# A change to a kernel

A Trainium2 kernel in raw Bass. Each change is traced through the code before it is run; then its result is given, and at the end why.

## The inputs

From the reference program:

~~~python
D_MODEL = 1024
BATCH = 1
SEQ = 128
DEPTH = 2
DEC_BATCH = 1
DEC_SEQ = 128
PAST_LEN = 128
GRID_W = 64
N_HEADS = 16
HEAD_DIM = D_MODEL // N_HEADS
D_DECAY_LORA = 64
D_AAA_LORA = 64
D_GATE_LORA = 128
GN_EPS = 64e-5
RMS_EPS = 1e-6
WIN_H = 8
WIN_W = 16
Q_COLS = 16
K_SPAN = Q_COLS + WIN_W
D_FF = 2816
N_EXPERTS = 8
TOP_K = 2
D_FF_EXPERT = 2816
ATTN_SCALE = HEAD_DIM ** -0.5
kernel_name = 'hybrid_rwkv7_natten_flow_step'
~~~

The reference program's inputs, by name, type and shape:

~~~text
x_prompt: float32 [1, 128, 1024]
x_sample: float32 [1, 128, 1024]
state_l0: float32 [1, 2, 16, 64, 64]
cache_k_l1: float32 [1, 16, 128, 64]
cache_v_l1: float32 [1, 16, 128, 64]
c: float32 [1, 1024]
c_ctx: float32 [1024]
l0_mod_w: float32 [1024, 6144]
l0_mod_b: float32 [6144]
l0_norm_mix_pre: float32 [1024]
l0_norm_mix_post: float32 [1024]
l0_norm_ffn_pre: float32 [1024]
l0_norm_ffn_post: float32 [1024]
l0_mu: float32 [6, 1024]
l0_wr: float32 [1024, 1024]
l0_wk: float32 [1024, 1024]
l0_wv: float32 [1024, 1024]
l0_wo: float32 [1024, 1024]
l0_w0: float32 [2, 1024]
l0_w1: float32 [2, 1024, 64]
l0_w2: float32 [2, 64, 1024]
l0_a0: float32 [2, 1024]
l0_a1: float32 [2, 1024, 64]
l0_a2: float32 [2, 64, 1024]
l0_g1: float32 [1024, 128]
l0_g2: float32 [128, 1024]
l0_k_k: float32 [1024]
l0_k_a: float32 [1024]
l0_r_k: float32 [16, 64]
l0_lnx_w: float32 [1024]
l0_lnx_b: float32 [1024]
l0_ffn_wg: float32 [1024, 2816]
l0_ffn_wu: float32 [1024, 2816]
l0_ffn_wd: float32 [2816, 1024]
l1_mod_w: float32 [1024, 6144]
l1_mod_b: float32 [6144]
l1_norm_mix_pre: float32 [1024]
l1_norm_mix_post: float32 [1024]
l1_norm_ffn_pre: float32 [1024]
l1_norm_ffn_post: float32 [1024]
l1_wqkv: float32 [1024, 3072]
l1_wo: float32 [1024, 1024]
l1_rpb: float32 [16, 15, 31]
l1_router_w: float32 [1024, 8]
l1_router_b: float32 [8]
l1_exp_wg: float32 [8, 1024, 2816]
l1_exp_wu: float32 [8, 1024, 2816]
l1_exp_wd: float32 [8, 2816, 1024]
~~~

## The kernel

This version passes the check below. Parts that the changes do not touch are left out, as marked.

~~~python
from contextlib import ExitStack
import concourse.bass as bass
import numpy as np
from concourse import mybir
F32 = mybir.dt.float32
F32R = mybir.dt.float32r
I32 = mybir.dt.int32
ALU = mybir.AluOpType
ACT = mybir.ActivationFunctionType
AX = mybir.AxisListType.X
P = 128
D = 1024
H = 16
N = D // H
T = 128
G = 2
TT = G * T
C = D // P
FF = 2816
FB = 2 * P
NS = FF // FB
# ... lines 22 to 25 left out
SLOTS = P
NOVER = (TT * 2) // (SLOTS + 1)
NJ = NE + NOVER + 1
DECAY = float(np.exp(-0.5))
# ... lines 30 to 34 left out
FFN_LOADS = 3 * NS
MOD_LOADS = 6 * D * C // LOAD
MOD_TILES = 6 * D // 512
BLK = 3 * D
# ... lines 39 to 41 left out
START = {"mod1": 3, "ffn": (3 + MOD_LOADS) % RING, "exp": 3}
UNITS = {"ffn": 0, "exp": 2 * FFN_LOADS}
EARLY = 4
MW = 32
def slot(phase, m):
# ... lines 47 to 61 left out
for _n, _w in [("ident", P), ("ones", P), ("heads", P),
               ("seen", 2 * 2 * P), ("pair", 2 * N), ("level", 2 * 5 * N), ("eye", N),
               ("window", P), ("slot", P), ("expert", NE), ("expert_rank", NE),
# ... lines 65 to 68 left out
def shape_constants():
# ... lines 70 to 84 left out
    k["slot"] = t + 0 * s
# ... lines 86 to 91 left out
        self.eng, self.sem, self.before, self.n, self.lead = eng, sem, 0, 0, 0
# ... lines 93 to 96 left out
    def enter(self, i, per):
        self.before, self.n, self.per = self.before + self.n, 0, per
        self.lead = self.before + i * per
    def leave(self, turns):
        if self.n != self.per:
            raise ValueError(f"the loop has {self.n} steps, not {self.per}")
        self.before += turns * self.per
        self.n, self.lead = 0, self.before
STEPS_DVE_MIX = 16
STEPS_ACT_MIX = 6
STEPS_POOL_MIX = 22
STEPS_DVE_ATT = 4
STEPS_DVE_JOB = 1
def build(nc, a):
    with ExitStack() as ctx:
        def sb(name, cols, dt=F32):
            return ctx.enter_context(nc.sbuf_tensor(name, [P, cols], dt))[:, :]
        def sem(name):
# ... lines 115 to 122 stand in the diff
            MIX = mix_area[:, :]
        HI = sb("HI", NBUF * UNIT, F32R).rearrange("p (n x) -> p n x", n=NBUF)
        LO = sb("LO", NBUF * UNIT, F32R).rearrange("p (n x) -> p n x", n=NBUF)
        XHI = sb("XHI", C * TT, F32R).rearrange("p (c t) -> p c t", c=C)
        XLO = sb("XLO", C * TT, F32R).rearrange("p (c t) -> p c t", c=C)
        HHI = sb("HHI", 2 * TT, F32R).rearrange("p (f t) -> p f t", f=2)
        HLO = sb("HLO", 2 * TT, F32R).rearrange("p (f t) -> p f t", f=2)
        MOD = sb("MOD", 2 * 6 * C * G).rearrange("p (l j g) -> p l j g", l=2, g=G)
        COND = sb("COND", C * MW).rearrange("p (c m) -> p c m", m=MW)
        GAIN = sb("GAIN", 4 * 2 * C * G).rearrange("p (l k c g) -> p l k c g", l=2, k=4, g=G)
        RMS = sb("RMS", TT)
        RSTD = RMS
        BIASES = sb("BIASES", 4)
        HID = sb("HID", 3 * TT).rearrange("p (n t) -> p n t", n=3)
        PAIR = sb("PAIR", C * 10).rearrange("p (c n) -> p c n", n=10)
        PS = [ctx.enter_context(nc.psum_tensor(f"PS{i}", [P, 512], F32))[:, :] for i in range(8)]
        def col(name):
            at, w = COLS[name]
            return COL[:, at:at + w]
        def con(name):
            at, w = KCON[name]
            return CON[:, at:at + w]
        IDENT, ONES, HEADS = con("ident"), con("ones"), con("heads")
        SEEN = con("seen").rearrange("p (e k t) -> p e k t", e=2, k=2)
        PAIRT = con("pair").rearrange("p (e t) -> p e t", e=2)
        EYE = con("eye")
        LEVEL = con("level").rearrange("p (e n t) -> p e n t", e=2, n=5)
        def raw_unit(phase, u):
            at = slot(phase, u // 2) * LOAD + u % 2 * UNIT
            return W[:, at:at + UNIT]
        extra = sb("extra", EXTRA)
        areas = {}
        WO1 = W_COLS - C * D
# ... lines 156 to 200 left out
        SFIN = scratch(0, 2 * N)
        XX = W[:, 2 * HALF:2 * HALF + C * TT]
        LORA = W[:, W_COLS - BLK:W_COLS]
        QK = [scratch(1, 2 * TT).rearrange("p (n t) -> p n t", n=2) for _ in range(2)]
        VA = [scratch(1, TT).rearrange("p (g i) -> p g i", g=G) for _ in range(2)]
        BIAS = [scratch(1, 6 * P).rearrange("p (h k) -> p h k", h=2) for _ in range(2)]
        SC = scratch(1, 6 * P).rearrange("p (h k) -> p h k", h=2)
        EX = scratch(1, 6 * P).rearrange("p (h k) -> p h k", h=2)
        PN = scratch(1, 6 * P).rearrange("p (h k) -> p h k", h=2)
        PT = scratch(1, 6 * P).rearrange("p (h k) -> p h k", h=2)
        MX = scratch(1, 4).rearrange("p (h s) -> p h s", h=2)
        NMX = scratch(1, 4).rearrange("p (h s) -> p h s", h=2)
        SUM = scratch(1, 4).rearrange("p (h s) -> p h s", h=2)
        RSUM = scratch(1, 4).rearrange("p (h s) -> p h s", h=2)
        areas[2] = [W_COLS, 0]
        SG = scratch(2, 2 * TT).rearrange("p (g f) -> p g f", g=G)
        HM = scratch(2, 2 * TT).rearrange("p (g f) -> p g f", g=G)
        flat = [b.rearrange("p c t -> p (c t)") for b in B]
# ... lines 219 to 225 stand in the diff
        RT = {n: scratch(2, G * NE).rearrange("p (g e) -> p g e", g=G) for n in names}
        R2 = [scratch(2, G) for _ in range(8)]
        CNT = scratch(2, 4 * NE).rearrange("p (n e) -> p n e", n=4)
        JOBP = scratch(2, G * NJ).rearrange("p (g j) -> p g j", g=G)
        JOBW = scratch(2, G * NJ).rearrange("p (g j) -> p g j", g=G)
# ... lines 231 to 237 stand in the diff
        col_in, con_in, x_in = sem("col_in"), sem("con_in"), sem("x_in")
        slot_full = [sem(f"slot_full{i}") for i in range(RING)]
        pair_full = [sem(f"pair_full{i}") for i in range(2)]
        apair_full = [sem(f"apair_full{i}") for i in range(2)]
        actx_full = [sem(f"actx_full{i}") for i in range(2)]
        wo_full = [sem(f"wo_full{i}") for i in range(2)]
        lora_full = sem("lora_full")
        wo_psum = [sem(f"wo_psum{i}") for i in range(2)]
        wo_sbuf = [sem(f"wo_sbuf{i}") for i in range(2)]
        eps_ready = sem("eps_ready")
        hi_ready, lo_ready, hi_used, lo_used = sem("hi_ready"), sem("lo_ready"), sem("hi_used"), sem("lo_used")
        mod_used, row_sbuf, mod_psum = sem("mod_used"), sem("row_sbuf"), sem("mod_psum")
        xhi_ready, x_split, hm_ready, ht_psum, hhi_ready, hlo_ready = (
            sem("xhi_ready"), sem("x_split"), sem("hm_ready"), sem("ht_psum"), sem("hhi_ready"),
            sem("hlo_ready"))
        yn_sbuf = sem("yn_sbuf")
        cond_ready, mod_ready = sem("cond_ready"), sem("mod_ready")
        sq_ready, sum_ready, root_ready = sem("sq_ready"), sem("sum_ready"), sem("root_ready")
        h_ready, x_ready = sem("h_ready"), sem("x_ready")
        mixed_ready, hid_psum, hid_sbuf = sem("mixed_ready"), sem("hid_psum"), sem("hid_sbuf")
        rkv_psum = sem("rkv_psum")
        prep_psum, prep_act, prep_pool, prep_dve = (sem("prep_psum"), sem("prep_act"), sem("prep_pool"),
                                                    sem("prep_dve"))
        chain_psum = [sem(f"chain_psum{i}") for i in range(2)]
        chain_sbuf = [sem(f"chain_sbuf{i}") for i in range(2)]
        gn_psum, gn_sbuf, gn_root, z_ready = sem("gn_psum"), sem("gn_sbuf"), sem("gn_root"), sem("z_ready")
        state_ready, state_out = sem("state_ready"), sem("state_out")
        gu_psum, sg_ready, yn_psum, yt_psum = sem("gu_psum"), sem("sg_ready"), sem("yn_psum"), sem("yt_psum")
        YT_BANKS = (1, 0, 2, 3)
        qkv_psum, qkv_sbuf, bias_ready = sem("qkv_psum"), sem("qkv_sbuf"), sem("bias_ready")
        kv_out = [sem(f"kv_out{i}") for i in range(2)]
        score_psum, score_ready, exp_ready, prob_ready = (sem("score_psum"), sem("score_ready"),
# ... lines 270 to 277 stand in the diff
        ey_psum, ey_sbuf, scat_psum, scat_acc = sem("ey_psum"), sem("ey_sbuf"), sem("scat_psum"), sem("scat_acc")
        y_out, moe_done = sem("y_out"), sem("moe_done")
        dve_order, last_order, act_order, pool_order = sem("dve_order"), sem("last_order"), sem("act_order"), sem("pool_order")
        gram_psum, gram_sbuf = sem("gram_psum"), sem("gram_sbuf")
        level_psum = [sem(f"level_psum{e}") for e in range(2)]
        level_mask = [sem(f"level_mask{e}") for e in range(2)]
        natural_sbuf = [sem(f"natural_sbuf{e}") for e in range(2)]
        turned_sbuf = [sem(f"turned_sbuf{e}") for e in range(2)]
        HALVES = (slice(0, N), slice(N, P))
        AHEAD = 2
        CH = 3
        rhs_psum, rhs_sbuf = sem("rhs_psum"), sem("rhs_sbuf")
        loads, had = {}, [0] * RING
        for name, n in (("mod0", MOD_LOADS), ("mod1", MOD_LOADS), ("ffn", FFN_LOADS), ("exp", 0)):
            loads[name] = list(had)
            for m in range(n):
                had[slot(name, m)] += 1
        def arrived(eng, phase, m, j=0):
            s = slot(phase, m)
            before = sum(slot(phase, x) == s for x in range(m))
# ... lines 298 to 300 left out
        def down_unit(s, n):
            return 8 + 6 * s + n if s < NS - 1 else 6 * NS - 2 + n
        def wo_tile(l, j, k):
            at = j * D + k * P
            if l == 0 and j >= 6:
                return B[2].rearrange("p c t -> p (c t)")[:, at - 6 * D:at - 6 * D + P]
# ... lines 307 to 310 left out
        def _(sp):
            def load(phase, m, src):
                s = slot(phase, m)
# ... lines 314 to 334 left out
            sp.dma_start(W[:, 0:6 * D], a["w_o"][0, :, 0:6 * D]).then_inc(wo_full[0], 16)
            sp.dma_start(B[2].rearrange("p c t -> p (c t)"), a["w_o"][0, :, 6 * D:8 * D]).then_inc(wo_full[1], 16)
# ... lines 337 to 339 left out
            for m in range(MOD_LOADS):
                if slot("mod1", m) == 0 and m < RING:
# ... lines 342 to 345 left out
            for m in range(FFN_LOADS):
                if m < RING:
                    sp.wait_ge(mod_used, 2 * MOD_LOADS + m - RING + 1)
                else:
                    sp.wait_ge(lo_ready, UNITS["ffn"] + 2 * (m - RING + 1))
                load("ffn", m, a["w_ffn"][m])
            sp.wait_ge(lo_ready, UNITS["exp"])
# ... lines 353 to 356 left out
            weights, context = slice(0, BLK), slice(BLK, HALF)
# ... lines 358 to 370 left out
            def job(j, e, following, first=1):
                for m in range(first, FFN_LOADS + 1):
                    sp.wait_ge(lo_ready, 2 * FFN_LOADS * j + UNITS["exp"] + 2 * (m - RING + 1))
# ... lines 374 to 376 left out
                    load("exp", m, src)
            for m in range(RING):
                if slot("exp", m) == WO1 // LOAD:
                    sp.wait_ge(wo_psum[1], 4)
                load("exp", m, a["w_exp"][0, m])
# ... lines 382 to 387 left out
            job(NE - 1, NE - 1, listed(slice(NE, NE + 1)))
# ... lines 389 to 396 left out
        def _(pe):
# ... lines 398 to 404 left out
            def turn(l, t):
                pe.wait_ge(row_sbuf, MOD_TILES * l + t + 1)
                for f in range(4):
# ... lines 408 to 410 left out
                    last = mm(out, ROW[l][t % 2][:, P * f:P * f + P], con("join"), start=True, stop=True)
                last.then_inc(mod_psum, 1)
            def modulation(l, lo, hi, turned=True):
                for t in range(lo, hi):
                    if MOD_TILES * l + t >= 2:
                        pe.wait_ge(row_sbuf, MOD_TILES * l + t - 1)
                    for half in range(2):
                        m = 2 * t + half
                        arrived(pe, f"mod{l}", m)
                        w = W[:, slot(f"mod{l}", m) * LOAD:(slot(f"mod{l}", m) + 1) * LOAD]
                        for k in range(4):
                            last = mm(PS[6 + t % 2][MW * k:MW * k + MW, :], COND[:, 4 * half + k], w[:, 512 * k:512 * k + 512],
                                      start=(half == 0), stop=(half == 1))
# ... lines 424 to 435 left out
            def norm_sum(n, chunks=range(4)):
                for i, b in enumerate(chunks):
                    norm_part(n, i, b, B[1])
            def project_out(l, src):
                squares = B[1 + l]
# ... lines 441 to 443 left out
                for b in range(4):
                    if b >= 2:
                        pe.wait_ge(wo_sbuf[l], b - 1)
                    for half in range(2):
                        for kc in range(C):
                            last = mm(PS[2 + b % 2][:, TT * half:TT * half + TT], wo_tile(l, 2 * b + half, kc),
# ... lines 450 to 458 left out
            def prep_project(c, r, p, n, half):
                w, w2 = wblock(p)
                if n == 0 and half == 0:
# ... lines 462 to 465 left out
                for kc in range(4 * half, 4 * half + 4):
                    last = mm(out, w[:, n, kc], B[n][:, kc], start=(kc == 0), stop=(kc == C - 1))
                if n == 1 and half == 1:
# ... lines 469 to 472 left out
            def prep_rkv(c, r, p):
                for n in range(3):
                    for half in range(2):
                        prep_project(c, r, p, n, half)
                prep_gate(p)
            def prep_lora(c, p):
                _, w2 = wblock(p)
                pe.wait_ge(prep_act, 4 * c + 1)
                for n in range(2):
                    for e in range(2):
                        rows = slice(N * e, N * e + N)
# ... lines 484 to 504 left out
            def heads(q):
                hl, g = q // 2, q % 2
                return slice(N * hl, N * hl + N), slice(T * g, T * g + T)
# ... lines 508 to 573 left out
            def outputs(c, p):
# ... lines 575 to 589 left out
                for hl in range(2):
                    for e in range(2):
                        rows = slice(N * hl, N * hl + N)
# ... lines 593 to 641 left out
            for n in range(3):
                pe.wait_ge(mixed_ready, n + 1)
                for kc in range(C):
                    last = mm(PS[2 + n][:, 0:TT], w1[:, n, kc], B[n][:, kc], start=(kc == 0), stop=(kc == C - 1))
# ... lines 646 to 669 left out
            project_out(0, HT)
# ... lines 671 to 674 left out
            def gate_up(phase, base, j, s, n, groups):
                def by(parts):
                    def run(w):
                        for g in range(groups):
                            for k in range(2):
                                for i, x in enumerate(parts):
                                    last = mm(PS[2 * (s % 2) + g], x[:, 2 * n + k, T * g:T * g + T],
                                              w[:, 512 * k:512 * k + 512],
                                              start=(n == 0 and k == 0 and i == 0 and len(parts) == 2),
                                              stop=(n == 3 and k == 1 and len(parts) == 1))
                        return last
                    return run
                unit(phase, gu_unit(s, n), j, by((XHI, XLO)), by((XHI,)))
            def turn_hidden(base, s, groups):
                pe.wait_ge(hm_ready, base + s + 1)
                for g in range(groups):
                    for f in range(2):
                        at = T * (groups * f + g)
                        last = nc.tensor.transpose(PS[2 * (s % 2)][:, at:at + T], HM[:, g, P * f:P * f + P], IDENT)
                last.then_inc(ht_psum, 1)
            def down(phase, base, j, s, groups):
                pe.wait_ge(hhi_ready, base + s + 1)
                pe.wait_ge(hlo_ready, base + s + 1)
                for f in range(2):
                    def by(parts):
                        def run(w):
                            for g in range(groups):
                                for half in range(2):
                                    for i, h in enumerate(parts):
                                        last = mm(PS[4 + 2 * g + half], h[:, f, T * g:T * g + T],
                                                  w[:, 512 * half:512 * half + 512],
                                                  start=(s == 0 and f == 0 and i == 0 and len(parts) == 2),
                                                  stop=(s == NS - 1 and f == 1 and len(parts) == 1))
                            return last
                        return run
                    unit(phase, down_unit(s, f), j, by((HHI, HLO)), by((HHI,)))
            def swiglu(phase, base, j, groups, between):
                for s in range(NS):
# ... lines 713 to 719 stand in the diff
                        down(phase, base, j, s - 1, groups)
                turn_hidden(base, NS - 1, groups)
                between()
                down(phase, base, j, NS - 1, groups)
            pe.wait_ge(x_split, 1)
            pe.wait_ge(mod_ready, 3)
            swiglu("ffn", 0, 0, G, lambda: None)
            pe.wait_ge(yn_sbuf, 1)
            for c in range(C):
                for g in range(G):
                    last = nc.tensor.transpose(PS[c // 2][:, TT * (c % 2) + T * g:TT * (c % 2) + T * g + T],
                                               YNAT[:, g, P * c:P * c + P], IDENT)
            last.then_inc(yt_psum, 1)
            norm_sum(4, YT_BANKS)
            norm_sum(5)
            def qkv(c, r, p):
                w = W[:, HALF * p:HALF * p + BLK].rearrange("p (n k m) -> p n k m", n=3, k=C)
                pe.wait_ge(apair_full[p], 16 * (r + 1))
                if not (isinstance(c, int) and c == 0):
                    pe.wait_ge(qkv_sbuf, 2 * c)
                for n in range(2):
                    for kc in range(C):
                        last = mm(PS[0][:, TT * n:TT * n + TT], w[:, n, kc], HT[:, kc],
                                  start=(kc == 0), stop=(kc == C - 1))
                last.then_inc(qkv_psum, 1)
                for g in range(G):
                    for kc in range(C):
                        last = mm(PS[1][:, P * g:P * g + P], HT[:, kc, T * g:T * g + T], w[:, 2, kc],
                                  start=(kc == 0), stop=(kc == C - 1))
                last.then_inc(qkv_psum, 1)
            def scores(c, p):
# ... lines 751 to 755 left out
                for hl in range(2):
                    rows = slice(N * hl, N * hl + N)
# ... lines 758 to 763 left out
            def attend(c, p, r):
# ... lines 765 to 779 left out
                for hl in range(2):
                    rows = slice(N * hl, N * hl + N)
# ... lines 782 to 794 left out
            project_out(1, B[1])
            norm_sum(7)
            pe.wait_ge(h_ready, 4)
            for g in range(G):
                for c in range(C):
                    last = nc.tensor.transpose(PS[2 * g + c // 4][:, P * (c % 4):P * (c % 4) + P],
                                               HT[:, c, T * g:T * g + T], IDENT)
            last.then_inc(hn_psum, 1)
            rw = col("router_w").rearrange("p (c e) -> p c e", c=C)
            for g in range(G):
                for c in range(C):
                    last = mm(PS[4][:, NE * g:NE * g + NE], HT[:, c, T * g:T * g + T], rw[:, c],
                              start=(c == 0), stop=(c == C - 1))
            last.then_inc(logit_psum, 1)
            pe.wait_ge(chosen, 1)
            ch = RT["CH"]
            mm(PS[5][:, 0:NE], SEEN[:, 0, 0], ch[:, 0], start=True, stop=True)
            mm(PS[5][:, NE:2 * NE], ONES, ch[:, 0], start=True, stop=False)
# ... lines 813 to 841 stand in the diff
                                  SELWT, start=True, stop=True)
# ... lines 843 to 848 stand in the diff
            with pe.Fori(0, over) as j:
                job(j + NE)
            norm_sum(8)
        @block.scalar
        def _(act):
            order = Order(act, act_order)
            fn = nc.scalar.activation
            act.dma_start(COL, a["cols"]).then_inc(col_in, 16)
            act.dma_start(XT, a["x"]).then_inc(x_in, 16)
            act.dma_start(CON, a["cons"]).then_inc(con_in, 16)
            act.wait_ge(col_in, 16)
            act.wait_ge(cond_ready, 1)
            fn(COND[:, :, 0:G], col("cond").rearrange("p (c g) -> p c g", g=G), ACT.Silu).then_inc(cond_ready, 1)
            def split(phase, u, j=0):
                at = 2 * FFN_LOADS * j + UNITS[phase] + u
                if u % 2 == 0:
                    arrived(act, phase, u // 2, j)
                if not isinstance(at, int) or at >= NBUF:
                    act.wait_ge(hi_used, at - NBUF + 1)
                    act.wait_ge(lo_ready, at - NBUF + 1)
                fn(HI[:, u % NBUF], raw_unit(phase, u), ACT.Copy).then_inc(hi_ready, 1)
            def rows(l, lo, hi):
                for t in range(lo, hi):
# ... lines 872 to 874 left out
                    fn(ROW[l][t % 2], PS[6 + t % 2], ACT.Copy).then_inc(row_sbuf, 1)
            def square(b, src, dst=B[1]):
                fn(dst[:, 2 * b:2 * b + 2], src, ACT.Square).then_inc(sq_ready, 1)
            def norm_root(n):
# ... lines 879 to 881 left out
                fn(RMS, PS[1][:, 0:TT], ACT.Sqrt, scale=1.0 / D, bias=BIASES[:, 0:1]).then_inc(root_ready, 1)
# ... lines 883 to 888 left out
            def wo_out(l):
                for b in range(4):
                    act.wait_ge(wo_psum[l], b + 1)
                    bank = PS[2 + b % 2].rearrange("p (c t) -> p c t", c=2)
                    square(b, bank, B[1 + l])
                    fn(B[0][:, 2 * b:2 * b + 2], bank, ACT.Copy).then_inc(wo_sbuf[l], 1)
# ... lines 895 to 905 left out
            fn(HID[:, 1], PS[3][:, 0:TT], ACT.Copy).then_inc(hid_sbuf, 1)
# ... lines 907 to 909 left out
            def prep_rkv(c):
# ... lines 911 to 914 left out
                fn(RKV[:, 0:2], PS[4].rearrange("p (n t) -> p n t", n=2), ACT.Copy)
# ... lines 916 to 918 left out
                fn(RKV[:, 2], PS[5][:, 0:TT], ACT.Copy)
                gate = GATE[:, c] if isinstance(c, int) else GATE[:, bass.ds(c, 1)].rearrange("p a t -> p (a t)")
                fn(gate, PS[5][:, TT:2 * TT], ACT.Copy).then_inc(prep_act, 1)
# ... lines 922 to 942 left out
            def right_side(c):
                act.wait_ge(rhs_psum, c + 1)
                for hl in range(2):
                    last = fn(RHSA[:, :, 2 * hl:2 * hl + 2], PS[hl][:, 0:4 * N].rearrange("p (e g i) -> p e g i", e=2, g=2),
                              ACT.Copy)
                last.then_inc(rhs_sbuf, 1)
            def solve0(e, c):
                act.wait_ge(chain_psum[e], CH * c + 1)
                fn(U[e], PS[e][:, 4 * N:8 * N].rearrange("p (q i) -> p q i", q=4), ACT.Copy).then_inc(chain_sbuf[e], 1)
            def solve1(e, c):
                then = HALVES[1 - e]
                act.wait_ge(chain_psum[e], CH * c + 2)
                fn(WU[e][then], PS[e][then, 0:4 * N].rearrange("p (q i) -> p q i", q=4), ACT.Copy)\
                    .then_inc(chain_sbuf[e], 1)
            def outputs(c):
# ... lines 958 to 960 left out
                fn(SFIN, PS[7][:, TT:TT + 2 * N], ACT.Copy).then_inc(state_ready, 1)
                fn(YT, PS[7][:, 0:TT], ACT.Copy).then_inc(gn_sbuf, 1)
# ... lines 963 to 1005 left out
            def swiglu(phase, base, j, groups):
                width = T * groups
                def gate(s):
                    act.wait_ge(lo_used, 2 * FFN_LOADS * j + UNITS[phase] + gu_unit(s, 3) + 1)
                    if not (phase == "ffn" and s == 0):
                        act.wait_ge(hm_ready, base + s)
                    for g in range(groups):
                        last = fn(SG[:, g], PS[2 * (s % 2) + g][:, 0:FB], ACT.Silu)
                    last.then_inc(sg_ready, 1)
                def hidden(s):
                    act.wait_ge(ht_psum, base + s + 1)
                    if s:
                        act.wait_ge(lo_used, 2 * FFN_LOADS * j + UNITS[phase] + down_unit(s - 1, 1) + 1)
                    fn(HHI[:, :, 0:width], PS[2 * (s % 2)][:, 0:2 * width].rearrange("p (f t) -> p f t", f=2),
                       ACT.Copy).then_inc(hhi_ready, 1)
                for s in range(NS):
                    for n in range(4):
                        if phase == "ffn" or gu_unit(s, n) >= AHEAD:
# ... lines 1024 to 1030 left out
                gate(NS - 1)
                for f in range(2):
                    split(phase, down_unit(NS - 1, f), j)
                return hidden
            act.wait_ge(h_ready, 2)
            fn(XHI, HT, ACT.Copy).then_inc(xhi_ready, 1)
            swiglu("ffn", 0, 0, G)(NS - 1)
            act.wait_ge(lo_used, UNITS["exp"])
            for g in range(G):
                for half in range(2):
                    last = fn(YNAT[:, g, 512 * half:512 * half + 512], PS[4 + 2 * g + half], ACT.Copy)
            last.then_inc(yn_sbuf, 1)
            act.wait_ge(yt_psum, 1)
            for b in YT_BANKS:
                bank = PS[b].rearrange("p (c t) -> p c t", c=2)
                fn(B[0][:, 2 * b:2 * b + 2], bank, ACT.Copy)
# ... lines 1047 to 1049 left out
            def attend_in(c, p):
                act.wait_ge(qkv_psum, 2 * c + 1)
                if not isinstance(c, int) or c >= 2:
                    half = (c - p) * 8
                    act.wait_ge(kv_out[p], 2 * half)
                    act.wait_ge(att_psum, c - 1)
                fn(QK[p], PS[0].rearrange("p (n t) -> p n t", n=2), ACT.Copy).then_inc(qkv_sbuf, 1)
                act.wait_ge(qkv_psum, 2 * c + 2)
                fn(VA[p], PS[1][:, 0:TT].rearrange("p (g i) -> p g i", g=G), ACT.Copy).then_inc(qkv_sbuf, 1)
            def attend(c, nxt):
# ... lines 1060 to 1067 left out
                if nxt is not None:
                    attend_in(*nxt)
                act.wait_ge(probT_psum, c + 1)
                if not (isinstance(c, int) and c == 0):
                    act.wait_ge(att_psum, c)
                for hl in range(2):
                    last = fn(PT[:, hl], PS[4 + hl][:, 0:3 * P], ACT.Copy)
                last.then_inc(probT_sbuf, 1)
                act.wait_ge(att_psum, c + 1)
                dst = B[1][:, c] if isinstance(c, int) else B[1][:, bass.ds(c, 1)].rearrange("p a t -> p (a t)")
                fn(dst, PS[6][:, 0:TT], ACT.Copy).then_inc(att_sbuf, 1)
            attend_in(0, 0)
            attend(0, (1, 1))
            with act.Fori(0, 3) as i:
                attend(2 * i + 1, (2 * i + 2, 0))
                attend(2 * i + 2, (2 * i + 3, 1))
            attend(7, None)
            wo_out(1)
# ... lines 1086 to 1106 stand in the diff
                    last = fn(YNAT[:, 0, 512 * half:512 * half + 512], PS[4 + half], ACT.Copy)
                last.then_inc(ey_sbuf, 1)
            gathered(0)
            for u in range(AHEAD):
                split("exp", u)
            with act.Fori(0, NE) as j:
                job(j)
            act.wait_ge(jobs_ready, 1)
            over = act.value_load(JOBI[0:1, NJ:NJ + 1], min_val=0, max_val=NOVER)
            with act.Fori(0, over) as j:
                job(j + NE)
            act.wait_ge(moe_done, 1)
            norm(8, ACC)
        @block.gpsimd
        def _(pool):
            order = Order(pool, pool_order)
            tt = nc.gpsimd.tensor_tensor
            def prep_keys(c, p):
# ... lines 1125 to 1131 left out
            def prep_shift(c):
                pool.wait_ge(prep_dve, 6 * c + 3)
                tt(CUX, CUM, LD, ALU.subtract).then_inc(prep_pool, 1)
# ... lines 1135 to 1174 left out
            def bias(c, r, p):
# ... lines 1176 to 1179 left out
                tt(BIAS[p][:, :, P:2 * P], raw, con("window").unsqueeze(1).to_broadcast([P, 2, P]), ALU.add)\
# ... lines 1181 to 1194 left out
        def _(dve):
            order = Order(dve, dve_order)
            tt, ts, stt = nc.vector.tensor_tensor, nc.vector.tensor_scalar, nc.vector.scalar_tensor_tensor
# ... lines 1198 to 1201 left out
            def split(phase, u, j=0):
# ... lines 1203 to 1206 left out
                tt(LO[:, u % NBUF], raw_unit(phase, u), HI[:, u % NBUF].bitcast(F32), ALU.subtract)\
                    .then_inc(lo_ready, 1)
            def gains(n, l, psum, lo, hi):
                dve.wait_ge(col_in, 16)
                dve.wait_ge(mod_psum, MOD_TILES * l + hi)
                j = slice(4 * lo, 4 * hi)
# ... lines 1213 to 1221 left out
            def norm_pre(n, l, k):
                dve.wait_ge(root_ready, n)
                order(nc.vector.reciprocal(RSTD, RMS))
                order(tt(B[1], XT, RSTD.unsqueeze(1).to_broadcast([P, C, TT]), ALU.mult))
                for c in range(C):
                    for g in range(G):
                        cs = slice(T * g, T * g + T)
                        last = ts(HT[:, c, cs], B[1][:, c, cs], GAIN[:, l, k, c, g:g + 1],
                                  MOD[:, l, (0 if k == 0 else 3) * C + c, g:g + 1], ALU.mult, ALU.add)
                last.then_inc(h_ready, 1)
            def norm_post(n, l, k, src, order=order):
                dve.wait_ge(root_ready, n)
                order(nc.vector.reciprocal(RSTD, RMS))
                order(tt(B[1], src, RSTD.unsqueeze(1).to_broadcast([P, C, TT]), ALU.mult))
                for c in range(C):
                    for g in range(G):
                        cs = slice(T * g, T * g + T)
                        last = stt(XT[:, c, cs], B[1][:, c, cs], GAIN[:, l, k, c, g:g + 1], XT[:, c, cs],
# ... lines 1240 to 1244 left out
            for n, (name, at, f, b) in enumerate((("w0", 0, 0.5, 0.0), ("w0", C, 0.5, 0.0), ("a0", 0, 0.5, 0.0),
# ... lines 1246 to 1248 left out
                last = ts(PAIR[:, :, n], col(name)[:, at:at + C], f, b, ALU.mult, ALU.add)
# ... lines 1250 to 1252 left out
            hh = HT.rearrange("p c (g t) -> p (c g) t", g=G)
# ... lines 1254 to 1257 left out
            order(stt(xx, xx, 0.5, hh, ALU.mult, ALU.subtract))
            xc = XX.rearrange("p (c t) -> p c t", c=C)
            for n, v in enumerate((1, 4, 5, 0, 2, 3)):
                if n >= 3:
                    dve.wait_ge(hid_psum, n - 2)
                for c in range(C):
                    last = stt(B[n % 3][:, c], xc[:, c], col("mu")[:, C * v + c:C * v + c + 1], HT[:, c],
# ... lines 1265 to 1268 left out
            def prep_params(c, r, p):
# ... lines 1270 to 1272 left out
                cs = slice(c, c + 1) if isinstance(c, int) else bass.ds(c, 1)
                s0 = W[:, HALF * p + BLK + 384:HALF * (p + 1)].rearrange("p (e i) -> p e i", e=2)
                ts(S0P[p], s0, float(np.exp(-CENTRE)), None, ALU.mult)
                nc.vector.tensor_copy(PP[p].unsqueeze(1), PAIR[:, cs]).then_inc(prep_dve, 1)
            def prep_floor(c):
                dve.wait_ge(prep_psum, 4 * c + 2)
                ts(SQ, PS[6][:, 0:TT], 1e-24, None, ALU.max).then_inc(prep_dve, 1)
# ... lines 1280 to 1283 left out
            def prep_scan(c):
                dve.wait_ge(prep_act, 4 * c + 2)
                for e in range(2):
                    for g in range(G):
                        cs = slice(T * g, T * g + T)
# ... lines 1289 to 1335 left out
            def solve2(e, c):
                then = slice(64, 128) if e == 0 else slice(0, 64)
# ... lines 1338 to 1344 left out
            def gn_tail(c, p):
# ... lines 1346 to 1350 left out
                order(ts(YS, YS, weight[:, 0:1], weight[:, 1:2], ALU.mult, ALU.add))
                bonus = BONUS[:, c] if isinstance(c, int) else BONUS[:, bass.ds(c, 1)].rearrange("p a t -> p (a t)")
                order(tt(YS, YS, bonus, ALU.add))
                dst = HT[:, c] if isinstance(c, int) else HT[:, bass.ds(c, 1)].rearrange("p a t -> p (a t)")
# ... lines 1355 to 1406 left out
            norm_post(2, 0, 1, B[0])
            norm_pre(3, 0, 2)
            def swiglu(phase, base, j, groups):
                width = T * groups
                def gated(s):
                    dve.wait_ge(sg_ready, base + s + 1)
                    if not (phase == "ffn" and s == 0):
                        dve.wait_ge(ht_psum, base + s)
                    for g in range(groups):
                        last = tt(HM[:, g], SG[:, g], PS[2 * (s % 2) + g][:, FB:2 * FB], ALU.mult)
                    last.then_inc(hm_ready, 1)
                def hidden(s):
                    dve.wait_ge(hhi_ready, base + s + 1)
                    tt(HLO[:, :, 0:width], PS[2 * (s % 2)][:, 0:2 * width].rearrange("p (f t) -> p f t", f=2),
                       HHI[:, :, 0:width].bitcast(F32), ALU.subtract).then_inc(hlo_ready, 1)
                for s in range(NS):
                    for n in range(4):
                        if phase == "ffn" or gu_unit(s, n) >= AHEAD:
# ... lines 1425 to 1431 left out
                gated(NS - 1)
                for f in range(2):
                    split(phase, down_unit(NS - 1, f), j)
                return hidden
            dve.wait_ge(xhi_ready, 1)
            tt(XLO, HT, XHI.bitcast(F32), ALU.subtract).then_inc(x_split, 1)
            gains(3, 1, PS[4], 0, MOD_TILES)
            swiglu("ffn", 0, 0, G)(NS - 1)
            norm_post(4, 0, 3, B[0])
            norm_pre(5, 1, 0)
            def attend(c, p):
# ... lines 1443 to 1452 left out
                ts(NMX, MX, -1.0, None, ALU.mult).then_inc(score_ready, 1)
# ... lines 1454 to 1457 left out
                for hl in range(2):
                    for s, (lo, hi) in enumerate(((0, P), (P, 3 * P))):
                        last = ts(PN[:, hl, lo:hi], EX[:, hl, lo:hi], RSUM[:, hl, s:s + 1], None, ALU.mult)
                last.then_inc(prob_ready, 1)
            attend(0, 0)
            with dve.Fori(0, 3) as i:
                order.enter(i, STEPS_DVE_ATT)
                attend(2 * i + 1, 1)
                attend(2 * i + 2, 0)
                order.leave(3)
            attend(7, 1)
            norm_post(6, 1, 1, B[0])
            norm_pre(7, 1, 2)
            lg, ex, pr, ra, oh1, pr2, oh2, chs, wt, pm = (RT[n] for n in names)
            def wide(x):
                return x.unsqueeze(2).to_broadcast([P, G, NE])
            def both(x):
                return x.unsqueeze(1).to_broadcast([P, G, NE])
            dve.wait_ge(logit_psum, 1)
# ... lines 1477 to 1482 stand in the diff
            order(tt(pr, ex, wide(R2[2]), ALU.mult))
            def first_largest(out, x, m, v):
                order(nc.vector.reduce_max(m, x, AX))
                order(tt(ra, x, wide(m), ALU.is_equal))
                order(tt(ra, ra, both(con("expert_rank")), ALU.mult))
                order(nc.vector.reduce_max(v, ra, AX))
                order(tt(out, ra, wide(v), ALU.is_equal))
            first_largest(oh1, pr, R2[3], R2[4])
            order(stt(pr2, oh1, -2.0, pr, ALU.mult, ALU.add))
            first_largest(oh2, pr2, R2[3], R2[4])
            order(tt(chs, oh1, oh2, ALU.add))
            tt(wt, pr, chs, ALU.mult).then_inc(chosen, 1)
            dve.wait_ge(chosen, 1)
            order(nc.vector.reduce_sum(R2[5], wt, AX))
            order(nc.vector.reciprocal(R2[6], R2[5]))
            nc.vector.memset(JOBP, -1.0)
            nc.vector.memset(JOBW, 0.0)
            order(nc.vector.memset(JOBE, 0.0))
            order(tt(JOBW[:, :, 0:NE], wt, wide(R2[6]), ALU.mult))
            dve.wait_ge(place_psum, 1)
            order(tt(pm, PS[5][:, 0:G * NE].rearrange("p (g e) -> p g e", g=G), chs, ALU.mult))
            order(ts(ra, chs, -1.0, 1e6, ALU.add, ALU.mult))
            order(tt(pm, pm, ra, ALU.add))
            nc.vector.tensor_copy(JOBP[:, :, 0:NE], pm)
            order(ts(CNT[:, 0], PS[5][:, 2 * NE:3 * NE], SLOTS + 0.5, None, ALU.is_gt))
            order(nc.vector.tensor_tensor_scan(CNT[:, 1], ONES[:, 0:NE], CNT[:, 0], 0.0, ALU.mult, ALU.add))
            order(tt(CNT[:, 2], CNT[:, 1], CNT[:, 0], ALU.subtract))
            order(ts(pm, pm, -float(SLOTS), None, ALU.add))
            for k in range(NOVER):
                order(stt(CNT[:, 3], CNT[:, 2], float(k), CNT[:, 0], ALU.is_equal, ALU.mult))
                order(tt(JT, both(CNT[:, 3]), pm, ALU.mult))
                order(nc.vector.reduce_sum(JOBP[:, :, NE + k:NE + k + 1], JT, AX))
                order(tt(JT, both(CNT[:, 3]), JOBW[:, :, 0:NE], ALU.mult))
                order(nc.vector.reduce_sum(JOBW[:, :, NE + k:NE + k + 1], JT, AX))
                order(tt(CNT[:, 3], CNT[:, 3], con("expert"), ALU.mult))
                order(nc.vector.reduce_sum(JOBE[:, NE + k:NE + k + 1], CNT[:, 3], AX))
            nc.vector.tensor_copy(JOBI[:, 0:NJ], JOBE)
            nc.vector.tensor_copy(JOBI[:, NJ:NJ + 1], CNT[:, 1, NE - 1:NE]).then_inc(jobs_ready, 1)
# ... lines 1521 to 1546 stand in the diff
                    part = ACC[:, 2 * b:2 * b + 2]
# ... lines 1548 to 1553 stand in the diff
            gathered(0)
            for u in range(AHEAD):
                split("exp", u)
            weights_turned(0)
            with dve.Fori(0, NE) as j:
                order.enter(j, STEPS_DVE_JOB)
                job(j)
                order.leave(NE)
            over = dve.value_load(JOBI[0:1, NJ:NJ + 1], min_val=0, max_val=NOVER)
            with dve.Fori(0, over) as j:
                order.enter(j, STEPS_DVE_JOB)
                job(j + NE)
            nc.vector.memset(RT["LG"], 0.0).then_inc(moe_done, 1)
            norm_post(8, 1, 3, ACC, Order(dve, last_order))
def pack(x):
    f = {n: np.asarray(v) for n, v in x.items()}
    def cols(v):
        v = v.reshape(-1, C, P)
# ... lines 1572 to 1583 left out
    c["r_k"] = cols(f["l0_r_k"].reshape(D))
# ... lines 1585 to 1599 left out
    e1 = [f[n].transpose(1, 0, 2).reshape(D, P) for n in ("l0_w1", "l0_a1")] + [f["l0_g1"]]
    out["w_lora"] = np.concatenate([tiles(w).reshape(P, D) for w in e1], 1)
    rkv = [tiles(f["l0_" + n]) for n in ("wr", "wk", "wv")]
    e2 = [f[n].reshape(P, C, P) for n in ("l0_w2", "l0_a2", "l0_g2")]
    out["w_rkv"] = np.stack([np.concatenate([w[:, j].reshape(P, D) for w in rkv] + [w[:, j] for w in e2] + [s0[j]], 1)
                             for j in range(C)])
    out["w_o"] = np.stack([tiles(f[f"l{l}_wo"]).reshape(P, C * D) for l in range(2)])
    def swiglu(wg, wu, wd):
        gu = in_loads(np.concatenate([moving(w, FB).reshape(NS, P, C, FB) for w in (wg, wu)], 3).reshape(NS, P, -1))
        dn = wd.reshape(NS, 2, P, D).transpose(0, 2, 1, 3).reshape(NS, P, LOAD)
        steps = [gu[0:2]] + [x for s in range(1, NS) for x in (gu[2 * s:2 * s + 2], dn[s - 1:s])] + [dn[NS - 1:]]
# ... lines 1611 to 1620 left out
    out["w_qkv"] = np.stack([np.concatenate([w[:, C * n + j].reshape(P, D) for n in range(3)]
# ... lines 1622 to 1624 left out
def unpack(r):
    x = r["out_x"].transpose(2, 1, 0).reshape(TT, D)
# ... lines 1627 to 1643 left out
~~~

## The check

Each version is built for the chip and then run in the instruction-level simulator with its race detector on. The run must end, and the outputs must be finite and agree with the reference within bounds. A version can fail by a data race, a semaphore race, a deadlock, NaN or inf, wrong values, a read of memory that it has not written, or a refusal by the build. The simulator fills memory that was never written with NaN and refuses most reads of bytes that still belong to an earlier tile. The race detector takes semaphore waits and drains, with what follows from them, as order. Queue order serves between TensorE's matmuls and transposes, except in the row-tile case below; on another engine it does not order a compute instruction's write after an earlier compute instruction's read, whatever the distance. It also counts as data races, when nothing orders them, two engines on one PSUM bank and 32-partition quadrant, reads included; two matmuls from different row tiles of one tiling mode into one bank and quadrant; and two Pool instructions in which different Q7 cores both read or both write the same 16 partitions, the cores being counted from each operand's start partition. A wait on an engine's compute instruction covers its earlier compute instructions. Most reads of SBUF or PSUM bytes last written under another tensor's name are refused, padding included.

## Change 1, to the kernel above

~~~diff
--- before.py
+++ after.py
@@ -115,8 +115,14 @@
             return ctx.enter_context(nc.semaphore(name))
         W = sb("W", W_COLS)
         XT = sb("XT", C * TT).rearrange("p (c t) -> p c t", c=C)
-        HT = sb("HT", C * TT).rearrange("p (c t) -> p c t", c=C)
-        B = [sb(f"B{i}", C * TT).rearrange("p (c t) -> p c t", c=C) for i in range(3)]
+        with nc.sbuf_tensor("HTB", [P, 3 * C * TT], F32) as htb_area:
+            HTB = htb_area[:, :].rearrange("p (n c t) -> p n c t", n=3, c=C)
+        HNLO = sb("HNLO", G * D, F32R).rearrange("p (g d) -> p g d", g=G)
+        HNHI = sb("HNHI", G * D, F32R).rearrange("p (g d) -> p g d", g=G)
+        sb("B1LOW", D)
+        SELR = sb("SELR", TT, F32R).rearrange("p (g s) -> p g s", g=G)
+        sb("B1HIGH", C * TT - D - TT)
+        HT, B = HTB[:, 0], [HTB[:, 1], HTB[:, 2], sb("B2", C * TT).rearrange("p (c t) -> p c t", c=C)]
         COL = sb("COL", NCOLS)
         CON = sb("CON", NCON)
         with nc.sbuf_tensor("MIX", [P, 2 * NBUF * UNIT + 2 * C * TT + 4 * TT], F32) as mix_area:
@@ -219,7 +225,6 @@
         AFTER_XX = 2 * HALF + C * TT
         ROW = [[W[:, AFTER_XX + 512 * i:AFTER_XX + 512 * i + 512] for i in range(2)],
                [flat[2][:, 512 * i:512 * i + 512] for i in range(2)]]
-        SEL = flat[1][:, D:D + TT].rearrange("p (g s) -> p g s", g=G)
         SELW = flat[1][:, D + TT:D + 2 * TT].rearrange("p (g s) -> p g s", g=G)
         SELWT = flat[1][:, D + 2 * TT:D + 3 * TT]
         names = ["LG", "EXL", "PR", "RA", "OH1", "PR2", "OH2", "CH", "WT", "PM"]
@@ -231,7 +236,7 @@
         JOBE = scratch(2, NJ)
         JT = scratch(2, G * NE).rearrange("p (g e) -> p g e", g=G)
         JOBI = sb("JOBI", NJ + 1, I32)
-        HN = B[0].rearrange("p c t -> p (c t)").rearrange("p (g d) -> p g d", g=G)
+        WARM = sb("WARM", 2)
         YNAT = B[1].rearrange("p c t -> p (c t)").rearrange("p (g d) -> p g d", g=G)
         YSB = B[1].rearrange("p c t -> p (c t)")[:, D:2 * D]
         ACC = B[2]
@@ -270,8 +275,8 @@
                                                           sem("exp_ready"), sem("prob_ready"))
         probT_psum, probT_sbuf, att_psum, att_sbuf = (sem("probT_psum"), sem("probT_sbuf"), sem("att_psum"),
                                                       sem("att_sbuf"))
-        hn_psum, hn_sbuf, logit_psum, logit_ready, logit_exp = (
-            sem("hn_psum"), sem("hn_sbuf"), sem("logit_psum"), sem("logit_ready"), sem("logit_exp"))
+        hn_psum, hn_sbuf, hn_split, logit_psum, logit_ready, logit_exp = (
+            sem("hn_psum"), sem("hn_sbuf"), sem("hn_split"), sem("logit_psum"), sem("logit_ready"), sem("logit_exp"))
         chosen, place_psum, jobs_ready = sem("chosen"), sem("place_psum"), sem("jobs_ready")
         sel_ready, gather_psum = sem("sel_ready"), sem("gather_psum")
         selT_psum, selT_sbuf = sem("selT_psum"), sem("selT_sbuf")
@@ -713,7 +718,8 @@
                     if phase == "exp" and s == 1:
                         pe.wait_ge(selT_sbuf, j + 1)
                     for n in range(4):
-                        gate_up(phase, base, j, s, n, groups)
+                        if phase == "ffn" or s or n:
+                            gate_up(phase, base, j, s, n, groups)
                         if n == 1 and s:
                             turn_hidden(base, s - 1, groups)
                     if s:
@@ -813,29 +819,32 @@
             mm(PS[5][:, NE:2 * NE], SEEN[:, 0, 0], ch[:, 1], start=False, stop=True)
             mm(PS[5][:, 2 * NE:3 * NE], ONES, ch[:, 0], start=True, stop=False)
             mm(PS[5][:, 2 * NE:3 * NE], ONES, ch[:, 1], start=False, stop=True).then_inc(place_psum, 1)
-            pe.wait_ge(hn_sbuf, 1)
+            pe.wait_ge(hn_split, 1)
             def gather(j):
                 pe.wait_ge(sel_ready, j + 1)
                 if not (isinstance(j, int) and j == 0):
                     pe.wait_ge(scat_acc, 4 * (j - 1) + 1)
-                for c in range(C):
-                    for g in range(G):
-                        last = mm(PS[1 + 2 * (c // 4)][:, P * (c % 4):P * (c % 4) + P], HN[:, g, P * c:P * c + P],
-                                  SEL[:, g], start=(g == 0), stop=(g == G - 1))
-                last.then_inc(gather_psum, 1)
+                for banks, part in (((1, 3), HNHI), ((6, 7), HNLO)):
+                    for c in range(C):
+                        for g in range(G):
+                            last = mm(PS[banks[c // 4]][:, P * (c % 4):P * (c % 4) + P], part[:, g, P * c:P * c + P],
+                                      SELR[:, g], start=(g == 0), stop=(g == G - 1))
+                    last.then_inc(gather_psum, 1)
             def turn_weights(j):
                 pe.wait_ge(sel_ready, j + 1)
                 for g in range(G):
                     last = nc.tensor.transpose(PS[2][:, P * g:P * g + P], SELW[:, g], IDENT)
                 last.then_inc(selT_psum, 1)
+            def first_unit(j):
+                pe.wait_ge(xhi_ready, j + 2)
+                pe.wait_ge(x_split, j + 2)
+                gate_up("exp", NS * j + NS, j, 0, 0, 1)
             def job(j):
-                pe.wait_ge(x_split, j + 2)
                 swiglu("exp", NS * j + NS, j, 1, lambda: gather(j + 1))
                 turn_weights(j + 1)
+                first_unit(j + 1)
                 pe.wait_ge(ey_sbuf, j + 1)
                 for b in range(4):
-                    if b == 2:
-                        pe.wait_ge(x_split, j + 3)
                     for half in range(2):
                         c = 2 * b + half
                         last = mm(PS[(6, 7, 1, 3)[b]][:, TT * half:TT * half + TT], YNAT[:, 0, P * c:P * c + P],
@@ -843,6 +852,7 @@
                     last.then_inc(scat_psum, 1)
             gather(0)
             turn_weights(0)
+            first_unit(0)
             with pe.Fori(0, NE) as j:
                 job(j)
             over = pe.value_load(JOBI[0:1, NJ:NJ + 1], min_val=0, max_val=NOVER)
@@ -1086,21 +1096,21 @@
             norm(7, XT)
             act.wait_ge(hn_psum, 1)
             for b in range(4):
-                last = fn(HN[:, b // 2, 512 * (b % 2):512 * (b % 2) + 512], PS[b], ACT.Copy)
-            last.then_inc(hn_sbuf, 1)
+                fn(HNHI[:, b // 2, 512 * (b % 2):512 * (b % 2) + 512], PS[b], ACT.Copy).then_inc(hn_sbuf, 1)
             act.wait_ge(logit_ready, 1)
             fn(RT["EXL"], RT["LG"], ACT.Exp).then_inc(logit_exp, 1)
             def gathered(j):
-                act.wait_ge(gather_psum, j + 1)
+                act.wait_ge(gather_psum, 2 * j + 1)
                 for b in range(2):
                     last = fn(XHI[:, 4 * b:4 * b + 4, 0:SLOTS], PS[1 + 2 * b].rearrange("p (c s) -> p c s", c=4),
                               ACT.Copy)
                 last.then_inc(xhi_ready, 1)
             def job(j):
+                fn(WARM[:, 1:2], WARM[:, 0:1], ACT.Silu)
                 hidden = swiglu("exp", NS * j + NS, j, 1)
                 hidden(NS - 1)
+                gathered(j + 1)
                 split("exp", 2 * FFN_LOADS, j)
-                gathered(j + 1)
                 split("exp", 2 * FFN_LOADS + 1, j)
                 act.wait_ge(lo_used, 2 * FFN_LOADS * (j + 1) + UNITS["exp"])
                 for half in range(2):
@@ -1477,6 +1487,11 @@
             order(tt(lg, PS[4][:, 0:G * NE].rearrange("p (g e) -> p g e", g=G), both(col("router_b")), ALU.add))
             order(nc.vector.reduce_max(R2[0], lg, AX))
             tt(lg, lg, wide(R2[0]), ALU.subtract).then_inc(logit_ready, 1)
+            for b in range(4):
+                half = slice(512 * (b % 2), 512 * (b % 2) + 512)
+                dve.wait_ge(hn_sbuf, b + 1)
+                last = tt(HNLO[:, b // 2, half], PS[b], HNHI[:, b // 2, half].bitcast(F32), ALU.subtract)
+            last.then_inc(hn_split, 1)
             dve.wait_ge(logit_exp, 1)
             order(nc.vector.reduce_sum(R2[1], ex, AX))
             order(nc.vector.reciprocal(R2[2], R2[1]))
@@ -1521,26 +1536,26 @@
             def select(j):
                 js = slice(j, j + 1) if isinstance(j, int) else bass.ds(j, 1)
                 for g in range(G):
-                    last = ts(SEL[:, g], con("slot"), JOBP[:, g, js], None, ALU.is_equal)
+                    last = ts(SELR[:, g], con("slot"), JOBP[:, g, js], None, ALU.is_equal)
                 order(last)
                 for g in range(G):
-                    last = ts(SELW[:, g], SEL[:, g], JOBW[:, g, js], None, ALU.mult)
+                    last = ts(SELW[:, g], SELR[:, g].bitcast(F32), JOBW[:, g, js], None, ALU.mult)
                 last.then_inc(sel_ready, 1)
             def weights_turned(j):
                 dve.wait_ge(selT_psum, j + 1)
                 nc.vector.tensor_copy(SELWT, PS[2][:, 0:TT]).then_inc(selT_sbuf, 1)
             def gathered(j):
-                dve.wait_ge(xhi_ready, j + 2)
+                dve.wait_ge(gather_psum, 2 * j + 2)
                 for b in range(2):
-                    last = tt(XLO[:, 4 * b:4 * b + 4, 0:SLOTS], PS[1 + 2 * b].rearrange("p (c s) -> p c s", c=4),
-                              XHI[:, 4 * b:4 * b + 4, 0:SLOTS].bitcast(F32), ALU.subtract)
+                    last = nc.vector.tensor_copy(XLO[:, 4 * b:4 * b + 4, 0:SLOTS],
+                                                 PS[6 + b].rearrange("p (c s) -> p c s", c=4))
                 last.then_inc(x_split, 1)
             def job(j):
                 select(j + 1)
                 hidden = swiglu("exp", NS * j + NS, j, 1)
                 hidden(NS - 1)
+                gathered(j + 1)
                 split("exp", 2 * FFN_LOADS, j)
-                gathered(j + 1)
                 split("exp", 2 * FFN_LOADS + 1, j)
                 for b in range(4):
                     dve.wait_ge(scat_psum, 4 * j + b + 1)
@@ -1548,6 +1563,7 @@
                     tt(part, part, PS[(6, 7, 1, 3)[b]].rearrange("p (c t) -> p c t", c=2), ALU.add)\
                         .then_inc(scat_acc, 1)
                 weights_turned(j + 1)
+            nc.vector.memset(WARM, 0.0)
             nc.vector.memset(ACC, 0.0).then_inc(scat_acc, 1)
             dve.wait_ge(scat_acc, 1)
             select(0)
~~~

### Trace

1. The diff, hunk by hunk.
- Allocation: HT, B[0], B[1] become views of `HTB`, whose context closes; `HNLO`, `HNHI`, `B1LOW`, `SELR`, `B1HIGH` are allocated next; B[2] stays a tensor of its own.
- `SEL` removed.
- `HN` removed; `WARM` [128, 2] added.
- Semaphore `hn_split` added.
- PE `swiglu`: unit (s=0, n=0) skipped for "exp".
- PE: waits on `hn_split`; `gather` writes banks 1, 3 from HNHI and 6, 7 from HNLO, two `gather_psum` increments; `first_unit` added; two `x_split` waits leave `job`.
- PE: `first_unit(0)` before the loop.
- ACT: copies PS[0..3] to HNHI, one `hn_sbuf` increment each; waits `gather_psum >= 2j+1`; a Silu on WARM opens `job`; `gathered` moves earlier.
- DVE: HNLO = PS[b] − HNHI, increments `hn_split`.
- DVE: `select` writes SELR; `gathered` copies PS[6], PS[7] to XLO; it moves earlier.
- DVE: `memset(WARM, 0.0)` added.

2. Aliasing. C·TT = 2048 columns, so HTB has 6144: HT 0–2047, B[0] 2048–4095, B[1] 4096–6143. The new tensors sum to 2048 + 2048 + 1024 + 256 + 768 = 6144. If they take the freed bytes in order, as the sizes imply, HNLO lies on HT, HNHI on B[0], SELR on B[1] columns 1024–1279, where `SEL` lay. Growth is WARM's 8 bytes per partition.

3. Is HT still read when HNLO overwrites it? PE reads HT in the transposes and the router matmuls, ending in `logit_psum`. DVE passes `dve.wait_ge(logit_psum, 1)` before the HNLO loop. HNLO is then read only under its own name, after `pe.wait_ge(hn_split, 1)`. That wait closes it.

4. HNHI and PSUM banks 0–3. HNHI takes the bytes and the ACT position of the old `HN`, behind `hn_psum`. DVE reads PS[b] after `hn_sbuf >= b+1`, so at b=0 ACT has finished bank 0 and may be on bank 1; the engines stay on different banks. PE's next writes to banks 1, 3, 2, 0 follow `hn_split`. `hn_sbuf` counts 1..4, all from ACT. The last norm, `norm_post(8, 1, 3, ACC, …)`, has ACC as source and does not read B[0].

5. SELR against YNAT. `YNAT[:, 0]` is B[1] columns 0–1023; SELW is 1280–1535, SELWT 1536–1791; SELR is clear of all three. `select(j+1)` rewrites SELR after PE's `gather(j)` read it: DVE's `gathered(j)` waited `gather_psum >= 2j+2`, the last increment of that gather. `norm_post(8)` writes all of B[1] before reading it. The bodies of ACT `norm` and `norm_part` are left out.

6. Operand legality. HNHI, HNLO and SELR are F32R written by ACT and DVE and fed to `mm` as an F32R pair, the form of XHI with HI. Each new DVE instruction has at most one PSUM input, and SELR is read through `.bitcast(F32)`. Each gather matmul writes 128 columns within one bank; each (start, stop) pair closes before the next `start` in that bank.

7. Gather counts. `gather(0)` raises `gather_psum` to 1 then 2; `gather(1)` to 3, 4; `gather(8)` to 17, 18. ACT waits 2j+1 (1, 3, 17) for banks 1, 3; DVE waits 2j+2 (2, 4, 18) for banks 6, 7. The readers share no bank. `xhi_ready` and `x_split` are 1 after the ffn phase and j+2 after `gathered(j)`, matching `first_unit(j)`.

8. Are banks 6, 7 free when `gather(j+1)` writes them? In job j−1 DVE's adds read banks 6, 7, 1, 3, then `weights_turned(j)` increments `selT_sbuf` to j+1. PE waits `selT_sbuf >= j+1` at s=1 of job j, before `between()`, and a wait on a DVE instruction covers its earlier ones. With groups=1, `down` uses banks 4, 5 only. For `gather(0)`, bank 6 was last read by ACT in `attend`, before the HNHI copies that `hn_split` follows.

9. The removed waits. The scatter into 6, 7, 1, 3 now follows `first_unit(j+1)`, which waits `xhi_ready >= j+3` and `x_split >= j+3`; these are the reads of 1, 3 and 6, 7, so the old `b == 2` wait is replaced. `first_unit` writes PS[0]; its last readers are `hidden(10)` (2·(10%2) = 0) on ACT and DVE, both before `gathered(j+1)` on their engines, hence covered. XHI and XLO are overwritten after `gather_psum`, a PE increment that follows every gate_up read of the job.

10. Can the new order deadlock? `first_unit(1)` needs unit 0 of job 1, made by `split("exp", 2 * FFN_LOADS, 0)`. On ACT that split now follows `gathered(1)`, which needs only `gather(1)`, issued before `down(NS-1)`. The split's `hi_used` wait names a unit NBUF back, which PE consumes before `first_unit`. ACT's later `lo_used >= 66(j+1) + UNITS["exp"]` is met by `down(NS-1)`, then `ey_sbuf` releases PE. No cycle appears in the printed lines; `unit` and NBUF's value are left out.

11. The first read of WARM. The writer is `nc.vector.memset(WARM, 0.0)`, with no increment of its own. ACT reads `WARM[:, 0:1]` at the top of `job(0)`, after `gathered(0)`, which waited `gather_psum >= 1`. That increment follows `pe.wait_ge(sel_ready, 1)`, and `sel_ready` comes from `select(0)`, after the memset on DVE. The chain orders the read, and Silu(0) is finite.

12. The repeated write of WARM. `fn(WARM[:, 1:2], WARM[:, 0:1], ACT.Silu)` writes column 1 on every trip, with no semaphore. Is the write of trip j+1 ordered after that of trip j by more than queue order? In trip j, `gate(0)` increments `sg_ready`, covering the earlier WARM instruction; DVE `gated(0)` waits on it and increments `hm_ready`; ACT `gate(1)` waits `hm_ready >= base + 1`. That wait precedes trip j+1. Column 1 is never read, and column 0 is never rewritten.

13. Reordered neighbours. ACT `gathered(j+1)` directly follows `hidden(10)`: it writes XHI from banks 1, 3 while `hidden` wrote HHI from bank 0. DVE `gathered` dropped `xhi_ready` but no longer reads XHI. PE `turn_weights(j+1)` writes bank 2 while ACT and DVE read 1, 3, 6, 7; bank 2's readers at s=9 precede `hlo_ready` and `hhi_ready`, waited on in `down`.

14. Values. SELR holds 0 or 1, so the gathers select rows of HNHI and HNLO; XHI + XLO carries the same high and low split as before. After the last job, the extra `first_unit` leaves an unfinished group in PS[0] that the printed lines never read, and its unit was already loaded in the passing code, and split by its `split("exp", 2 * FFN_LOADS, j)`.

15. Weighing. No printed line gives a certain fault. The riskiest new access is the scatter matmul into banks 6 and 7 against DVE's new reads there, closed by `pe.wait_ge(x_split, j + 2)` in `first_unit(j + 1)`; next is HNLO over HT, closed by `dve.wait_ge(logit_psum, 1)`. The remaining exposure lies in the placement of the aliased tensors and the tensor-name rule on B[1]. The version is forecast to pass.

Verdict before the run: it passes the check (chance of passing: 66 in 100).

### Result

The version passed the check. It also gave the right result on a Trainium2 chip.

## Why change 1 passed

A near version read memory that it had not written, or went out of bounds:

~~~text
RuntimeError: Attempt to read data for sbuf tensor HTB (id: 8) accessed memory that's potentially conflicting with
  - SELR (line 113, 
~~~

From that version to this one:

~~~diff
--- before.py
+++ after.py
@@ -226,5 +226,4 @@
         ROW = [[W[:, AFTER_XX + 512 * i:AFTER_XX + 512 * i + 512] for i in range(2)],
                [flat[2][:, 512 * i:512 * i + 512] for i in range(2)]]
-        SEL = flat[1][:, D:D + TT].rearrange("p (g s) -> p g s", g=G)
         SELW = flat[1][:, D + TT:D + 2 * TT].rearrange("p (g s) -> p g s", g=G)
         SELWT = flat[1][:, D + 2 * TT:D + 3 * TT]
@@ -1541,5 +1540,5 @@
                 order(last)
                 for g in range(G):
-                    last = ts(SELW[:, g], SEL[:, g], JOBW[:, g, js], None, ALU.mult)
+                    last = ts(SELW[:, g], SELR[:, g].bitcast(F32), JOBW[:, g, js], None, ALU.mult)
                 last.then_inc(sel_ready, 1)
             def weights_turned(j):
~~~

The fragile place is the aliasing. `HTB` is freed, and `HNLO`, `HNHI`, `B1LOW`, `SELR`, `B1HIGH` sum to its 6144 columns. `SELR` therefore lies on B[1] columns 1024–1279, the bytes of the old view `SEL = flat[1][:, D:D + TT]`, which belongs to `HTB`. The deciding rule comes from the check's description: most reads of bytes last written under another tensor's name are refused.

`select` writes `ts(SELR[:, g], con("slot"), JOBP[:, g, js], None, ALU.is_equal)`. Both readers use that name: the gather matmul takes `SELR[:, g]`, and the weights are formed by `ts(SELW[:, g], SELR[:, g].bitcast(F32), JOBW[:, g, js], None, ALU.mult)`. `order(last)` stands between the write and the DVE read.

The near version kept `SEL` and read `SEL[:, g]` in that last line. That is a read of `HTB` over bytes just written as `SELR`, and the message names both tensors: "sbuf tensor HTB" conflicting with "SELR". As printed here, cut short, it names no instruction; the `SELW` line is the only read that differs, and with that read changed the version passes. The message also confirms that `SELR` overlaps `HTB`.

Since both names likely cover the same bytes, the near version would likely compute the same values on a chip; not run.

The trace in hindsight. Steps 2, 5 and 6 decided it: the placement of SELR over `SEL`, and the read through `SELR[:, g].bitcast(F32)`. Step 6 noted that read only for legality and did not tie it to the tensor-name rule; step 15 left that rule open. The pass settles it for this version, and the near version's message confirms the overlap of `SELR` with `HTB` assumed in step 2, though not the exact columns. Steps 5 (`norm`, `norm_part`), 10 (`unit`, NBUF), 8 (`scores` and `attend`; it names no last reader of bank 7 for `gather(0)`) and 14 (loads of the extra unit) leaned partly on left-out lines; the run bears them out.

To carry over. When a change gives part of a buffer a second tensor name to change its dtype, list every reader of those bytes and check that each uses the name of the last writer, with a bitcast where the old dtype is needed.
